# A change to a kernel

A Trainium2 kernel in Tile. Each change is traced through the code before it is run; then its result is given, and at the end why.

## The inputs

From the reference program:

~~~python
D_MODEL = 1024
BATCH = 1
SEQ = 1024
DEPTH = 1
DEC_BATCH = 8
DEC_SEQ = 1
PAST_LEN = 2048
PAGE_SIZE = 128
D_MIX = D_MODEL
D_RWKV = D_MIX // 2
D_ATTN = D_MIX - D_RWKV
HEAD_DIM = 64
H_RWKV = D_RWKV // HEAD_DIM
N_Q_HEADS = D_ATTN // HEAD_DIM
N_KV_HEADS = max(1, N_Q_HEADS // 4)
GQA_GROUP = N_Q_HEADS // N_KV_HEADS
D_KV = N_KV_HEADS * HEAD_DIM
D_DECAY_LORA = 32
D_AAA_LORA = 32
D_GATE_LORA = 96
D_SHIFT = 3 * D_RWKV + D_DECAY_LORA + D_AAA_LORA + D_GATE_LORA
D_IN_PROJ = D_SHIFT + D_ATTN + 2 * D_KV
WINDOW = 128
ATTN_BLOCK = 128
ROPE_DIM = HEAD_DIM // 4
ROPE_THETA = 500000.0
ATTN_SCALE = HEAD_DIM ** -0.5
D_FF = 4 * D_MODEL
RMS_EPS = 1e-6
LNX_EPS = 64e-5
NEG_INF = -1e30
kernel_name = 'hymba_rwkv7_swa_sink_decode_step'
_first_inputs = setup_inputs
~~~

The reference program's inputs, by name, type and shape:

~~~text
x_prompt: float32 [1, 1024, 1024]
x_sample: float32 [8, 1, 1024]
state_wkv: float32 [1, 8, 8, 64, 64]
state_shift: float32 [1, 8, 1, 1696]
cache_k_win: float32 [1, 8, 128, 2, 64]
cache_v_win: float32 [1, 8, 128, 2, 64]
norm_mix_w: float32 [1, 1024]
w_in: float32 [1, 1024, 2464]
mu_shift: float32 [1, 1696]
w0: float32 [1, 512]
w_decay_up: float32 [1, 32, 512]
a0: float32 [1, 512]
w_a_up: float32 [1, 32, 512]
w_g_up: float32 [1, 96, 512]
k_k: float32 [1, 512]
k_a: float32 [1, 512]
r_k: float32 [1, 8, 64]
ln_x_w: float32 [1, 512]
ln_x_b: float32 [1, 512]
q_norm_w: float32 [1, 64]
k_norm_w: float32 [1, 64]
sinks: float32 [1, 8]
w_out: float32 [1, 1024, 1024]
norm_ffn_w: float32 [1, 1024]
w_ffn_up: float32 [1, 1024, 4096]
w_ffn_down: float32 [1, 4096, 1024]
~~~

## The kernel

This version passes the check below. Parts that the changes do not touch are left out, as marked.

~~~python
import math
from contextlib import ExitStack
import numpy as np
import concourse.bacc as bacc
import concourse.bass as bass
import concourse.tile as tile
from concourse import mybir
from concourse.bass_utils import run_bass_kernel_spmd
F32 = mybir.dt.float32
F32R = mybir.dt.float32r
ALU = mybir.AluOpType
AF = mybir.ActivationFunctionType
AX = mybir.AxisListType
MUL, ADD, SUB, MAX, POW = ALU.mult, ALU.add, ALU.subtract, ALU.max, ALU.pow
NT = 1032
NP = 1024
NS = 8
QS = [(0, 256), (256, 256), (512, 256), (768, 264)]
OC = [(0, 512), (512, 256), (768, 264)]
WR, WH, SM = 4, 3, 3
CW = math.exp(-0.5)
RMS_EPS = 1e-6
LNX_EPS = 64e-5
NEG = -1e30
CST = {}
def _consts():
    parts, off = [], 0
    def add(name, a):
        nonlocal off
        a = np.asarray(a, np.float32)
        b = np.zeros((128, a.shape[1]), np.float32)
        b[: a.shape[0]] = a
        CST[name] = (off, a.shape[1])
        parts.append(b)
        off += a.shape[1]
# ... lines 36 to 59 left out
    for pt in range(128):
# ... lines 61 to 63 left out
def _rope_tables():
    inv = (500000.0 ** (-np.arange(8) * 0.125)).astype(np.float32)
    pos = np.concatenate([np.arange(NP), np.full(NS, 2048)]).astype(np.float32)
    ang = (inv[:, None] * pos[None]).astype(np.float32).astype(np.float64)
    c = np.ones((128, NT), np.float32)
    s = np.zeros((128, NT), np.float32)
    for r in range(128):
        if r % 64 < 16:
            c[r] = np.cos(ang[r % 8])
            s[r] = np.sin(ang[r % 8])
    return np.stack([c, s], 1)
PF = {}
def layout(inp):
# ... lines 77 to 80 left out
    def tiles(w):
        K, F = w.shape
        return w.reshape(2, K // 256, 128, F // 128, 128).transpose(3, 0, 2, 1, 4)
# ... lines 84 to 96 left out
    def add(name, v, rows=128):
        v = v.reshape(-1, rows)
        b = np.ones((v.shape[0], 128), np.float32)
        b[:, :rows] = v
        PF[name] = sum(c.shape[0] for c in cols)
        cols.append(b)
# ... lines 103 to 116 left out
    d["sinks_s"] = np.tile(g["sinks"][0], 8)[:, None]
# ... lines 118 to 122 left out
    def bhx(v):
        return np.broadcast_to(v.reshape(v.shape[0], 8, 1, 64), (8, 8, 2, 64)).reshape(128, 64)
    def half(v):
        return np.broadcast_to(v.reshape(v.shape[0], 8, 2, 32), (8, 8, 2, 32)).reshape(128, 32)
# ... lines 127 to 138 left out
OUTS = {
# ... lines 140 to 149 left out
def build(tc, A, stop=None):
    nc = tc.nc
    V, S, G, T, SP = nc.vector, nc.scalar, nc.gpsimd, nc.tensor, nc.sync
    PSUM = bass.MemoryType.PSUM
    es = ExitStack()
    def pool(name, side=None, space=None):
        kw = dict(reuse_waits="tile") if space is None else dict(space=space)
        if side:
            kw["side"] = side
        return tc.tile_pool(name=name, bufs=1, **kw)
    def act(out, in_, func=AF.Copy, **kw):
        S.activation(out=out, in_=in_, func=func, **kw)
    def tt(e, out, a, b, op):
        e.tensor_tensor(out=out, in0=a, in1=b, op=op)
    def ts(e, out, a, s1, op0, s2=None, op1=None):
        if op1 is None:
            e.tensor_scalar(out=out, in0=a, scalar1=s1, scalar2=None, op0=op0)
        else:
            e.tensor_scalar(out=out, in0=a, scalar1=s1, scalar2=s2, op0=op0, op1=op1)
    def stt(out, a, s, b, op0, op1):
        V.scalar_tensor_tensor(out=out, in0=a, scalar=s, in1=b, op0=op0, op1=op1)
    def mm(out, lhsT, rhs, start=True, stop=True):
        T.matmul(out, lhsT, rhs, start=start, stop=stop)
    def red(out, in_, op):
        V.tensor_reduce(out=out, in_=in_, op=op, axis=AX.X)
    def bc(ap, shape):
        return ap.to_broadcast(shape)
    PS = {}
    def psum_phase(name, bufs):
        if PS:
            PS["cm"].__exit__(None, None, None)
        cm = pool(name, space=PSUM)
        PS.update(cm=cm, p=cm.__enter__(), b=bufs)
    def pt(shape, tag, name):
        return PS["p"].tile(shape, F32, tag=tag, bufs=PS["b"][tag], name=name)
    def run(*streams):
        live = [(iter(gens), [], width) for gens, width in streams]
        while live:
            for st in list(live):
                src, active, width = st
                while len(active) < width:
                    g = next(src, None)
                    if g is None:
                        break
                    active.insert(0, g)
                for g in list(active):
                    if next(g, active) is active:
                        active.remove(g)
                if not active and len(active) < width:
                    g = next(src, None)
                    if g is None:
                        live.remove(st)
                    else:
                        active.append(g)
    const = es.enter_context(pool("const", "left"))
    dram = es.enter_context(pool("dram", space=bass.MemoryType.DRAM))
    wp = es.enter_context(pool("w", "left"))
    rwc = es.enter_context(pool("rwc", "right"))
    zone = ExitStack()
    hp = zone.enter_context(pool("h", "left"))
    ap_ = zone.enter_context(pool("attn", "left"))
    rws = ExitStack()
    xsp = rws.enter_context(pool("xs", "right"))
    rp = rws.enter_context(pool("rw", "right"))
    rf = rws.enter_context(pool("rwf", "right"))
    psum_phase("psA", {"d": 3, "a": 2, "z": 1, "c": 1, "y": 1})
    XT = {}
    def load_x(c):
        c0, n = QS[c]
        xt = hp.tile([128, 8, n], F32, tag="xt", bufs=1, name="xt")
        for k in range(0, 8, 2):
            SP.dma_start(xt[:, k:k + 2, :], A["xT"][:, k:k + 2, c0:c0 + n])
        XT[c] = xt
    load_x(0)
    ncst = sum(n for _, n in CST.values())
    cst = const.tile([128, ncst], F32, name="cst")
    SP.dma_start(cst, A["cst"])
    C = {k: cst[:, o:o + n] for k, (o, n) in CST.items()}
    ident = C["ident"]
    npf = PF["n"]
    pf = const.tile([128, npf], F32, name="pf")
    SP.dma_start(pf, A["pf"])
    def par(n, i=0):
        return pf[:, PF[n] + i:PF[n] + i + 1]
    pm = const.tile([128, 1], F32, name="pm")
    G.memset(pm, -0.5)
    mixd = dram.tile([128, 8, NT], F32, name="mixd")
    zscr = dram.tile([3, 8, 512], F32, name="zscr")
    lop = [0, 1, 1]
    def load_half(src, M=128):
        raw = wp.tile([128, 4, M], F32, tag="wr", bufs=WR, name="wraw")
        SP.dma_start(raw, src)
        hi = wp.tile([128, 4, M], F32R, tag="wh", bufs=WH, name="whi")
        act(hi, raw)
        lo = wp.tile([128, 4, M], F32R, tag="wl", bufs=WH, name="wlo")
        lop[0] += 1
        tt(G if lop[1] and lop[0] % 3 == 0 else V, lo, raw, hi.bitcast(F32), SUB)
        return hi, lo
    def mm3(ps, w, xh, xl):
        for k in range(8):
            hi, lo = w[k // 4]
            j = k % 4
            mm(ps, hi[:, j, :], xh[:, k, :], start=(k == 0), stop=False)
            mm(ps, hi[:, j, :], xl[:, k, :], start=False, stop=False)
            mm(ps, lo[:, j, :], xh[:, k, :], start=False, stop=(k == 7))
    def split(hi, lo, src, e=None):
        act(hi, src)
        tt(e or V, lo, src, hi.bitcast(F32), SUB)
    def rms_bcast(pl, ssq, n, name):
        nb = (n + 127) // 128
        pr = pt([128, nb], "d", "ps_" + name)
        for b in range(nb):
            mm(pr[:, b:b + 1], ssq[:, 128 * b:128 * b + 128], C["ones"])
        rs = pl.tile([128, 4], F32, tag="rs", bufs=2, name="rs_" + name)[:, :nb]
        ts(V, rs, pr, 1.0 / 1024, MUL, RMS_EPS, ADD)
        tt(G, rs, rs, bc(pm, [128, nb]), POW)
        pb = pt([128, n], "d", "pb_" + name)
        for b in range(nb):
            w = min(128, n - 128 * b)
            mm(pb[:, 128 * b:128 * b + w], bc(rs[:, b:b + 1], [128, 128]), ident[:, :w])
        return pb
    HH = [None, None]
    def hprep(c):
        c0, n = QS[c]
        if c not in XT:
            load_x(c)
        xt = XT[c]
        e = V if c == 0 else G
        ssq = hp.tile([128, 384], F32, tag="ssq", bufs=1, name="ssq")
        if n % 128:
            G.memset(ssq[:, n:384], 1.0)
        for k in range(8):
            if k == 0:
                act(ssq[:, :n], xt[:, k, :], AF.Square)
            else:
                sq = hp.tile([128, n], F32, tag="hf", bufs=3, name="sq")
                act(sq, xt[:, k, :], AF.Square)
                tt(e, ssq[:, :n], ssq[:, :n], sq, ADD)
        yield
        pb = rms_bcast(hp, ssq, n, f"m{c}")
        hi = hp.tile([128, 8, n], F32R, tag="hh", bufs=1, name="hh")
        lo = hp.tile([128, 8, n], F32R, tag="hl", bufs=1, name="hl")
        for k in range(8):
            hf = hp.tile([128, n], F32, tag="hf", bufs=3, name="hf")
            stt(hf, xt[:, k, :], par("norm_mix_w", k), pb, MUL, MUL)
            split(hi[:, k, :], lo[:, k, :], hf, G if k % 2 else V)
        HH[:] = [hi, lo]
        if c < 3:
            load_x(c + 1)
    def dense(src, M, c, consumer):
        n = QS[c][1]
        w = [load_half(src[i], M) for i in range(2)]
        ps = pt([M, n], "d", "ps_d")
        mm3(ps, w, *HH)
        r = consumer(c, n, ps)
        if r is not None:
            yield from r
        yield
    dv = rwc.tile([128, 14 + 4 * 6], F32, name="dv")
# ... lines 309 to 316 left out
    fp = rwc.tile([128, 4, 4], F32, name="fp")
# ... lines 318 to 326 left out
    wdec = rwc.tile([33, 512], F32, name="wdec")
    SP.dma_start(wdec, A["w_dec"])
    wga = rwc.tile([128, 512], F32, name="wga")
    SP.dma_start(wga, A["w_ga"])
    ssf = rwc.tile([128, 2, 8], F32, name="ssf")
    SP.dma_start(ssf, A["ssf"])
    ps9 = rwc.tile([128, 20, 9], F32, name="ps9")
    G.memset(ps9[:, 19, :], 0.0)
    mixs = rwc.tile([128, 8, 8], F32, name="mixs")
    pcol = rwc.tile([128, 14, 2], F32, name="pcol")
    qs = rwc.tile([128, 4, 8], F32, name="qs")
    qb = rwc.tile([128, 8, 8], F32, name="qb")
    G.memset(qb, 0.0)
    krs = rwc.tile([128, 8], F32, name="krs")
    sinks = rwc.tile([128, 8], F32, name="sinks")
    sinks_s = rwc.tile([64, 1], F32, name="sinks_s")
    SP.dma_start(sinks, A["sinks"])
    SP.dma_start(sinks_s, A["sinks_s"])
    def p9(i, P, rows, o):
        G.tensor_copy(ps9[:rows, i, 0:8], P[:rows, o:o + 8])
        G.tensor_copy(ps9[:rows, i, 8:9], P[:rows, o - 1:o])
    def shifted(rows, mui, dst_fn, i9):
        def consumer(c, n, ps):
            P = hp.tile([128, 1 + n], F32, tag="P", bufs=2, name="P")[:rows]
# ... lines 351 to 356 left out
            a = hp.tile([128, n], F32, tag="Pa", bufs=1, name="Pa")[:rows]
# ... lines 358 to 363 left out
    TW, GL, XQ = {}, {}, {}
    def lora(c):
        n = QS[c][1]
        tw = TW[c] = rwc.tile([33, n], F32, tag="tw", bufs=2, name="tw")
        gl = GL[c] = rwc.tile([128, n], F32, tag="gl", bufs=2, name="gl")
        G.memset(tw[32:33, :], 1.0)
        def dst(t, j, rows):
            def f(c, n, P, a, mu):
                m = min(n, 256)
                stt(t[:rows, :m], P[:, :m], mu, a[:, :m], MUL, ADD)
                if m < n:
                    stt(t[:rows, m:], ssf[:rows, j, :], mu, a[:, m:], MUL, ADD)
                if j == 0:
                    act(t[0:32, :], t[0:32, :], AF.Tanh)
                else:
                    act(t[0:96, :], t[0:96, :], AF.Tanh, scale=0.5)
                    ts(G, t[0:96, :], t[0:96, :], 0.5, MUL, 0.5, ADD)
            return f
        yield dense(A["w_wl"], 32, c, shifted(32, 0, dst(tw, 0, 32), 19))
        yield dense(A["w_in"][0], 128, c, shifted(128, 1, dst(gl, 1, 128), 18))
    def pair_tiles(c):
        yield from lora(c)
        xq = XQ[c] = xsp.tile([128, 12, 256], F32, tag="xq", bufs=2, name="xq")
        for p in range(4):
            for j in range(3):
                def dst(c, n, P, a, mu, j=j, p=p):
                    stt(xq[:, 3 * p + j, :], P[:, 0:256], mu, a[:, 0:256], MUL, ADD)
                yield dense(A["w_in"][1 + 3 * p + j], 128, c, shifted(128, 2 + 4 * j + p, dst, 4 * j + p))
    def ctile(name, bufs=2):
        return ap_.tile([128, 264], F32, tag=name, bufs=bufs, name=name)
    def head_rs(sq, n, name):
        nb = n // 128
        pr = pt([128, 3, 2], "d", "ps_" + name)
        for b in range(nb):
            mm(pr[:, b, :], sq[:, 128 * b:128 * b + 128], C["sel2"])
        rs = ap_.tile([128, 3, 2], F32, tag="hrs", bufs=2, name="hrs")
        ts(V, rs[:, :nb], pr[:, :nb], 1.0 / 64, MUL, RMS_EPS, ADD)
        if n % 128:
            mm(pr[:8, nb, :], sq[:, 128 * nb:128 * nb + 8], C["sel2"])
            G.memset(rs[:, nb, :], 1.0)
            ts(V, rs[:8, nb, :], pr[:8, nb, :], 1.0 / 64, MUL, RMS_EPS, ADD)
            nb += 1
        tt(G, rs[:, :nb], rs[:, :nb], bc(pm.unsqueeze(2), [128, nb, 2]), POW)
        return rs
    def bcast_rs(pb, rs, n):
        nb = (n + 127) // 128
        rep = ap_.tile([128, 3, 2, 64], F32, tag="rep", bufs=1, name="rep")
        V.tensor_copy(rep[:, :nb], bc(rs[:, :nb, :].unsqueeze(3), [128, nb, 2, 64]))
        for b in range(nb):
            w = min(128, n - 128 * b)
            mm(pb[:, 128 * b:128 * b + w], rep[:w, b].rearrange("p a b -> p (a b)"), ident[:w, :w])
    RT = {}
    def rope(out, xin, c, n):
        t1 = ctile("t1", 1)
        tt(G, t1[:, :n], xin, RT[c][:, 0, :n], MUL)
        ps = pt([128, n], "d", "ps_rope")
        mm(ps, C["rope"], xin)
        tt(V, out, ps, RT[c][:, 1, :n], MUL)
        tt(V, out, out, t1[:, :n], ADD)
    KR, KS, VT, QT = {}, {}, {}, {}
    def kcons(c, n, ps):
        c0 = QS[c][0]
        RT[c] = ap_.tile([128, 2, n], F32, tag="ropet", bufs=1, name="ropet")
        SP.dma_start(RT[c], A["ropet"][:, :, c0:c0 + n])
        sq, kw = ctile("qsq"), ctile("qw")
        act(sq[:, :n], ps, AF.Square)
        act(kw[:, :n], ps)
        if c == 3:
            p9(16, kw, 128, 256)
        kr = KR[c] = ap_.tile([128, 128 + n], F32, tag="kr", bufs=2, name="kr")
        ks = KS[c] = ap_.tile([128, 384], F32, tag="ks", bufs=2, name="ks")
        if c:
            G.tensor_copy(kr[:, 0:128], KR[c - 1][:, 256:384])
            G.tensor_copy(ks[:, 0:128], KS[c - 1][:, 256:384])
        yield
        rs = head_rs(sq, n, "krs")
        yield
        pb = pt([128, n], "d", "pb_k")
        bcast_rs(pb, rs, n)
        stt(kw[:, :n], kw[:, :n], par("k_w"), pb, MUL, MUL)
        yield
        rope(kr[:, 128:128 + n], kw[:, :n], c, n)
        act(ks[64:128, 128:384], kr[0:64, 128:384])
        act(ks[0:64, 128:384], kr[64:128, 128:384])
        if c == 3:
            G.tensor_copy(krs, kr[:, 384:392])
    def vcons(c, n, ps):
        vw = ctile("qw")
        act(vw[:, :n], ps)
        if c == 3:
            p9(17, vw, 128, 256)
        vt = VT[c] = ap_.tile([128, 2, 128], F32, tag="vt", bufs=3, name="vt")
        yield
        pv = pt([128, 2, 128], "d", "ps_v")
        for b in range(2):
            T.transpose(pv[:, b, :], vw[:, 128 * b:128 * b + 128], ident)
        V.tensor_copy(vt, pv)
    def qcons(qt):
        def consumer(c, n, ps):
            qr = ap_.tile([128, n], F32, tag=f"qr{qt}", bufs=1, name="qr")
            rs8 = ap_.tile([128, 2, 2], F32, tag=f"rs8{qt}", bufs=1, name="rs8")
            QT[qt] = qr, rs8
            sq, qw = ctile("qsq"), ctile("qw")
            act(sq[:, :n], ps, AF.Square)
            act(qw[:, :n], ps, AF.Copy, scale=par("q_w"))
            yield
            rope(qr, qw[:, :n], c, n)
            rs = head_rs(sq, n, "qrs")
            ts(G, rs8, rs[:, :2, :], 0.125, MUL, 0.0, ADD)
            if c == 3:
                yield
                rep = ap_.tile([128, 2, 64], F32, tag="reps", bufs=1, name="reps")
                V.tensor_copy(rep[:8], bc(rs[:8, 2, :].unsqueeze(2), [8, 2, 64]))
                pb = pt([128, 8], "d", "pb_q")
                mm(pb, rep[:8].rearrange("p a b -> p (a b)"), ident[:8, :8])
                tt(V, qs[:, qt, :], qr[:, 256:264], pb, MUL)
                for x in range(2):
                    o = 64 * (qt // 2)
                    G.tensor_copy(qb[o:o + 64, :, 2 * qt + x], qs[64 * x:64 * x + 64, qt, :])
        return consumer
    def kvq_tiles(c):
        yield dense(A["w_in"][17], 128, c, kcons)
        yield dense(A["w_in"][18], 128, c, vcons)
        for qt in range(4):
            yield dense(A["w_in"][13 + qt], 128, c, qcons(qt))
    def attn(c, qt):
        qr, rs8 = QT[qt]
        kv = qt // 2
        st = ap_.tile([128, 6, 2, 2], F32, tag="st", bufs=3, name="st")
        sms = []
        for x in range(2):
            src = (KR if x == kv else KS)[c]
            ps = pt([128, 2, 256], "d", "ps_s")
            for j in range(2):
                o = 128 if c == 0 and j == 0 else 0
                mm(ps[:, j, o:], qr[64 * x:64 * x + 64, 128 * j:128 * j + 128],
                   src[64 * x:64 * x + 64, 128 * j + o:128 * j + 256])
            sm = ap_.tile([128, 2, 256], F32, tag="sm", bufs=SM, name="sm")
            if c == 0:
                G.memset(sm[:, 0, :128], NEG)
                tt(V, sm[:, 0, 128:], ps[:, 0, 128:], C["amask"][:, 128:], ADD)
                tt(V, sm[:, 1, :], ps[:, 1, :], C["amask"], ADD)
            else:
                tt(V, sm, ps, bc(C["amask"].unsqueeze(1), [128, 2, 256]), ADD)
            red(st[:, 0, x, :], sm, MAX)
            sms.append(sm)
        yield
        sk = bc(sinks[:, 2 * qt:2 * qt + 2].unsqueeze(2), [128, 2, 2])
        r8 = rs8.rearrange("p n x -> p x n")
        tt(V, st[:, 0], st[:, 0], r8, MUL)
        tt(V, st[:, 0], st[:, 0], sk, MAX)
        ts(V, st[:, 1], st[:, 0], -1.0, MUL)
        tt(V, st[:, 2], sk, st[:, 0], SUB)
        act(st[:, 3], st[:, 2], AF.Exp)
        for x in range(2):
            for j in range(2):
                act(sms[x][:, j, :], sms[x][:, j, :], AF.Exp, scale=rs8[:, j, x:x + 1],
                    bias=st[:, 1, x, j:j + 1], accum_out=st[:, 4, x, j:j + 1])
        tt(V, st[:, 4], st[:, 4], st[:, 3], ADD)
        V.reciprocal(out=st[:, 5], in_=st[:, 4])
        for x in range(2):
            for j in range(2):
                ts(V, sms[x][:, j, :], sms[x][:, j, :], st[:, 5, x, j:j + 1], MUL)
        pTs = []
        for x in range(2):
            yield
            pp = pt([128, 2, 2, 128], "d", "ps_pt")
            pT = ap_.tile([128, 2, 2, 128], F32, tag="pT", bufs=2, name="pT")
            for j in range(2):
                for b in range(2):
                    if c + j + b > 0:
                        T.transpose(pp[:, j, b, :], sms[x][:, j, 128 * b:128 * b + 128], ident)
            if c == 0:
                act(pT[:, 0, 1, :], pp[:, 0, 1, :])
                act(pT[:, 1], pp[:, 1])
            else:
                act(pT, pp)
            pTs.append(pT)
        yield
        po = pt([128, 2, 128], "d", "ps_o")
        for x in range(2):
            for j in range(2):
                bs = [b for b in range(2) if c + j + b > 0]
                for b in bs:
                    jb = j + b - 1
                    vt = VT[c][:, jb] if jb >= 0 else VT[c - 1][:, 1]
                    mm(po[64 * x:64 * x + 64, j, :], vt[:, 64 * kv:64 * kv + 64],
                       pTs[x][:, j, b, :], start=(b == bs[0]), stop=(b == 1))
        ot = ap_.tile([128, 256], F32, tag="ot", bufs=1, name="ot")
        V.tensor_copy(ot, po.rearrange("p j t -> p (j t)"))
        SP.dma_start(mixd[:, 4 + qt, 256 * c:256 * c + 256], ot)
    FT = {"t": ([128, 512], 2), "ff": ([128, 2, 512], 1), "E1": ([128, 2, 4, 65], 1), "E2": ([128, 2, 4, 65], 1),
          "bk": ([128, 2, 4, 2, 64], 1), "Ms": ([128, 32, 32], 1), "Xs": ([128, 8, 32], 1), "xt": ([128, 8, 32], 1)}
    BT = {"T11": ([128, 8, 32], 1), "Z1": ([128, 8, 32], 1), "R0": ([128, 2, 64], 2), "Hs": ([128, 2, 64], 2),
          "ym": ([128, 3, 8], 1), "ty": ([128, 512], 2)}
    def ft(tag, name=None):
        pl, (sh, b) = (rf, FT[tag]) if tag in FT else (rp, BT[tag])
        return pl.tile(sh, F32, tag=tag, bufs=b, name=name or tag)
    def rtile(shape, tag):
        return rp.tile(shape, F32, tag=tag, bufs=1, name=tag)
    sets, Hst, hcur = [], [], [0, 0]
    def new_sets():
        for i in range(2):
            e = dict(AT=rtile([128, 2, 2, 4, 128], f"AT{i}"), BK=rtile([128, 2, 4, 128], f"BK{i}"),
                     UV=rtile([128, 2, 4, 2, 64], f"UV{i}"), ar=rtile([128, 2, 4, 2, 64], f"ar{i}"),
                     X=rtile([128, 2, 4, 64], f"X{i}"), bv=rtile([128, 2, 256], f"bv{i}"),
                     sc=rtile([128, 2, 5], f"sc{i}"), rs2=rtile([128, 2, 4], f"rs2{i}"),
                     ms=dram.tile([2, 2, 2, 4, 32, 32], F32, name=f"ms{i}"),
                     xd=dram.tile([2, 8, 4, 2, 2, 4, 32], F32, name=f"xd{i}"))
            G.memset(e["X"], 0.0)
            sets.append(e)
            Hst.append([rtile([128, 2, 64], f"H{i}_{j}") for j in range(2)])
# ... lines 576 to 578 left out
    def front(d):
        q, p0 = d // 2, 2 * (d % 2)
        e = sets[d % 2]
        tw, gl, xq = TW[q], GL[q], XQ[q]
        xr, xk, xv = [xq[:, 3 * p0 + j:3 * p0 + j + 4:3, :] for j in range(3)]
        U = [(u, p0 + u, slice(128 * (p0 + u), 128 * (p0 + u) + 128)) for u in range(2)]
# ... lines 585 to 648 left out
        Ms, Xs = ft("Ms"), ft("Xs")
# ... lines 650 to 657 left out
        BK, UV = e["BK"], e["UV"]
# ... lines 659 to 695 left out
    def back(d):
# ... lines 697 to 721 left out
        H = Hst[dd][hcur[dd] % 2]
# ... lines 723 to 728 left out
        py = pt([128, 2, 2, 2, 64], "y", "py")
        for c in range(4):
# ... lines 731 to 763 left out
            H = Hn
# ... lines 765 to 781 left out
        yield
        pyT = pt([128, 2, 2, 128], "z", "pyT")
        for u in range(2):
            for b in range(2):
                i = 4 * u + 2 * b
                T.transpose(pyT[:, u, b, :], yc[:, i:i + 2, :].rearrange("p h i -> p (h i)"), ident)
        o1 = ft("ty", "o1").rearrange("p (u t) -> p u t", u=2)
        b4 = lambda t: t.rearrange("p (b e t) -> p b e t", b=2, e=2)
        for u in range(2):
            lw = par("ln_x_w", p0 + u)
            stt(o1[0:64, u], pyT[0:64, u].rearrange("p b t -> p (b t)"), lw[0:64], bv[0:64, u], MUL, ADD)
            for e_ in range(2):
                stt(b4(o1[:, u])[64:128, :, e_], pyT[64:128, u, :, 64 - 64 * e_:128 - 64 * e_], lw[64:128],
                    b4(bv[:, u])[64:128, :, e_], MUL, ADD)
        yield
        pg = pt([128, 2, 256], "z", "pg")
        for u in range(2):
            p = p0 + u
            mm(pg[:, u], wga[0:96, 128 * p:128 * p + 128], GL[q][0:96, 0:256])
        for u in range(2):
            stt(o1[:, u], o1[:, u], par("ln_x_b", p0 + u), pg[:, u], ADD, MUL)
        SP.dma_start(mixd[:, p0:p0 + 2, t0:t0 + 256], o1)
    def rwkv(q):
        run(([front(2 * q)], 1))
        run(([front(2 * q + 1)], 1), ([back(2 * q)], 1))
        run(([back(2 * q + 1)], 1))
    def tails(sp):
        SP.dma_start(A["o_kws"][:, 0:127, :], A["ck"][:, 1:128, :])
        SP.dma_start(A["o_vws"][:, 0:127, :], A["cv"][:, 1:128, :])
        SP.dma_start(A["o_vwp"], VT[3][:, 1, :])
        kwt = sp.tile([128, 2, 128], F32, tag="p9t", bufs=1, name="kwt")
        ps = pt([128, 2, 128], "d", "ps_kw")
        T.transpose(ps[:, 0, :], KR[3][:, 256:384], ident)
        T.transpose(ps[:8, 1, :], krs, ident)
        V.tensor_copy(kwt[:, 0, :], ps[:, 0, :])
        V.tensor_copy(kwt[:8, 1, :], ps[:8, 1, :])
        SP.dma_start(A["o_kwp"], kwt[:, 0, :])
        SP.dma_start(A["o_kws"][:, 127, :], kwt[:8, 1, :])
    def decode(sp):
        kc = sp.tile([128, 8, 128], F32, tag="big", bufs=2, name="kc")
        vc = sp.tile([128, 8, 128], F32, tag="big", bufs=2, name="vc")
        SP.dma_start(kc[:, :, 0:127], A["ck_f"][:, :, 1:128])
        SP.dma_start(vc[0:127, :, :], A["cv_t"][1:128, :, :])
        G.tensor_copy(kc[:, :, 127], krs)
        ps = pt([9, 2, 128], "d", "ps_t9kv")
        for j in range(2):
            mm(ps[:, j, :], ps9[:, 16 + j, :], ident)
        kv9 = sp.tile([9, 2, 128], F32, name="kv9")
        V.tensor_copy(kv9, ps)
        SP.dma_start(A["o_vws"][:, 127, :], kv9[0:8, 1, :])
        vd = dram.tile([8, 128], F32, name="vd")
        SP.dma_start(vd, kv9[0:8, 1, :])
        SP.dma_start(vc[127:128, :, :], vd.unsqueeze(0))
        pss = pt([128, 64], "d", "ps_ss")
        for b in range(8):
            mm(pss[:, 8 * b:8 * b + 8], kc[:, b, :], qb[:, b, :])
        ss = sp.tile([128, 64], F32, name="ss")
        V.tensor_copy(ss, pss)
        psT = pt([64, 128], "d", "ps_sT")
        T.transpose(psT, ss, ident)
        sst = sp.tile([64, 8], F32, name="sst")
        red(sst[:, 0:1], psT, MAX)
        ts(V, sst[:, 0:1], sst[:, 0:1], 0.125, MUL)
        tt(V, sst[:, 0:1], sst[:, 0:1], sinks_s, MAX)
        ts(V, sst[:, 1:2], sst[:, 0:1], -1.0, MUL)
        tt(V, sst[:, 2:3], sinks_s, sst[:, 0:1], SUB)
        act(sst[:, 3:4], sst[:, 2:3], AF.Exp)
        sp_ = sp.tile([64, 128], F32, name="sp_")
        act(sp_, psT, AF.Exp, scale=0.125, bias=sst[:, 1:2], accum_out=sst[:, 4:5])
        tt(V, sst[:, 4:5], sst[:, 4:5], sst[:, 3:4], ADD)
        V.reciprocal(out=sst[:, 5:6], in_=sst[:, 4:5])
        ts(V, sp_, sp_, sst[:, 5:6], MUL)
        psP = pt([128, 64], "d", "ps_sP")
        T.transpose(psP, sp_, ident[:64, :64])
        spT = sp.tile([128, 64], F32, name="spT")
        V.tensor_copy(spT, psP)
        pso = pt([128, 8, 8], "d", "ps_so")
        for b in range(8):
            mm(pso[:, b, :], vc[:, b, :], spT[:, 8 * b:8 * b + 8])
        for kv in range(2):
            for x in range(2):
                V.tensor_copy(mixs[64 * x:64 * x + 64, 4 + 2 * kv:6 + 2 * kv, :],
                              pso[64 * kv:64 * kv + 64, :, 4 * kv + x:4 * kv + 4:2].rearrange("p b q -> p q b"))
    def sample(sp):
        tw, gl = TW[3], GL[3]
        s1 = sp.tile([128, 8, 64], F32, name="s1")
        SP.dma_start(s1, A["sp1"])
        s2 = sp.tile([128, 4, 32], F32, name="s2")
        SP.dma_start(s2, A["sp2"])
        pd = dram.tile([3, 8, 512], F32, name="pd")
        for j in (0, 1, 2, 4):
            p9t = sp.tile([9, 4, 128], F32, tag="p9t", bufs=1, name="p9t")
            i0 = 0 if j < 4 else 2
            ps = pt([9, 4, 128], "d", "ps_9")
            for i in range(i0, 4):
                mm(ps[:, i, :], ps9[:, 4 * j + i, :], ident)
            V.tensor_copy(p9t[:, i0:4, :], ps[:, i0:4, :])
            if j < 4:
                segs = [(0, 4, 0, 128, 512 * j)]
                SP.dma_start(pd[j], p9t[0:8].rearrange("b i f -> b (i f)"))
            else:
                segs = [(3, 1, 0, 32, 1536), (2, 1, 96, 128, 1568), (2, 1, 0, 96, 1600)]
            for i, n, a, b, o in segs:
                w = (b - a) * n
                SP.dma_start(A["o_shs"][:, o:o + w], p9t[0:8, i:i + n, a:b])
                SP.dma_start(A["o_shp"][:, o:o + w], p9t[8:9, i:i + n, a:b])
            yield
        sl = slice(256, 264)
        for j, (l, r) in enumerate([(tw[0:33, sl], wdec), (gl[96:128, sl], wga[96:128, :]), (gl[0:96, sl], wga[0:96, :])]):
            zt = sp.tile([9, 512], F32, tag="p9t", bufs=1, name="zt")[0:8]
            ps = pt([8, 512], "d", "ps_z")
            mm(ps, l, r)
            V.tensor_copy(zt, ps)
            SP.dma_start(zscr[j], zt)
            yield
        def rep(src, name):
            t = sp.tile([128, 64], F32, name=name)
            SP.dma_start(t, bc(src.rearrange("b (h f) -> (b h) f", f=64).unsqueeze(1), [64, 2, 64]))
            return t
        def hlf(src, name):
            t = sp.tile([128, 32], F32, name=name)
            SP.dma_start(t, src.rearrange("b (g f) -> (b g) f", f=32))
            return t
        r, k, z, a = rep(pd[0], "s_r"), rep(pd[1], "s_k"), rep(zscr[0], "s_z"), rep(zscr[1], "s_a")
        v, g = hlf(pd[2], "s_v"), hlf(zscr[2], "s_g")
        W = G
        def mixin(x, mu, prev):
            tt(W, prev, prev, x, SUB)
            tt(W, prev, prev, mu, MUL)
            tt(W, x, x, prev, ADD)
        mixin(r, s1[:, 0, :], s1[:, 2, :])
        mixin(k, s1[:, 1, :], s1[:, 3, :])
        mixin(v, s2[:, 0, :], s2[:, 1, :])
        yield
        act(z, z, AF.Tanh, scale=0.5)
        ts(V, z, z, 0.5 * CW, MUL, 0.5 * CW, ADD)
        act(z, z, AF.Exp, scale=-1.0)
        tt(W, a, a, s1[:, 7, :], ADD)
        act(a, a, AF.Tanh, scale=0.5)
        ts(V, a, a, 0.5, MUL, 0.5, ADD)
        kk = sp.tile([128, 64], F32, name="s_kk")
        tt(W, kk, k, s1[:, 4, :], MUL)
        q2 = sp.tile([128, 64], F32, name="s_q2")
        tt(W, q2, kk, kk, MUL)
        sc = sp.tile([128, 8], F32, name="s_sc")
# ... lines 927 to 930 left out
        kn = sp.tile([128, 64], F32, name="s_kn")
# ... lines 932 to 935 left out
        bvec = sp.tile([128, 64], F32, name="s_b")
        tt(W, bvec, kk, a, MUL)
        ts(V, kk, kk, -1.0, MUL)
        tt(W, q2, r, kn, MUL)
        tt(W, q2, q2, s1[:, 6, :], MUL)
        red(sc[:, 1:2], q2, ADD)
        yield
        sa = sp.tile([128, 32], F32, name="s_sa")
        y = sp.tile([128, 32], F32, name="s_y")
        IB = 4
        ov = lambda t: bc(t.unsqueeze(1), [128, IB, 64])
        oi = lambda t: bc(t.unsqueeze(2), [128, IB, 64])
        for hf in range(2):
            St = sp.tile([128, 16, 64], F32, tag="big", bufs=2, name="St")
            SP.dma_start(St.rearrange("p i j -> p (i j)"), A["state"][:, 1024 * hf:1024 * hf + 1024])
            for i in range(0, 16, IB):
                sl_ = slice(16 * hf + i, 16 * hf + i + IB)
                t3 = lambda: sp.tile([128, IB, 64], F32, tag="t3", bufs=3, name="s_t3")
                w1, w2, w3, w4 = t3(), t3(), t3(), t3()
                Sb = St[:, i:i + IB, :]
                tt(W, w1, Sb, ov(kk), MUL)
                red(sa[:, sl_], w1, ADD)
                tt(W, Sb, Sb, ov(z), MUL)
                tt(W, w2, oi(sa[:, sl_]), ov(bvec), MUL)
                tt(W, Sb, Sb, w2, ADD)
                tt(W, w3, oi(v[:, sl_]), ov(kn), MUL)
                tt(W, Sb, Sb, w3, ADD)
                tt(V, w4, Sb, ov(r), MUL)
                red(y[:, sl_], w4, ADD)
                yield
            SP.dma_start(A["o_wkvs"][:, 1024 * hf:1024 * hf + 1024], St.rearrange("p i j -> p (i j)"))
        red(sc[:, 2:3], y, ADD)
        ps = pt([128, 1], "d", "ps_m")
        mm(ps, C["pair2"], sc[:, 2:3])
        ts(V, sc[:, 3:4], ps, 1.0 / 64, MUL)
        ts(V, y, y, sc[:, 3:4], SUB)
        y2 = sp.tile([128, 32], F32, name="s_y2")
        tt(V, y2, y, y, MUL)
        red(sc[:, 4:5], y2, ADD)
        yield
        ps = pt([128, 1], "d", "ps_v2")
        mm(ps, C["pair2"], sc[:, 4:5])
        ts(V, sc[:, 5:6], ps, 1.0 / 64, MUL, LNX_EPS, ADD)
        tt(G, sc[:, 5:6], sc[:, 5:6], pm, POW)
        stt(y, y, sc[:, 5:6], s2[:, 2, :], MUL, MUL)
        tt(V, y, y, s2[:, 3, :], ADD)
        stt(y, v, sc[:, 1:2], y, MUL, ADD)
        tt(V, y, y, g, MUL)
        yield
        ps = pt([32, 128], "d", "ps_ys")
        T.transpose(ps, y, ident)
        pv = ps.rearrange("i (b k h x) -> i b k h x", b=8, k=4, h=2)
        for h in range(2):
            for x in range(2):
                o = 64 * h + 32 * x
                V.tensor_copy(mixs[o:o + 32, 0:4, :], pv[:, :, :, h, x].rearrange("i b k -> i k b"))
    run(([hprep(0)], 1))
    for c in range(4):
        run((pair_tiles(c), 1))
        if c == 0:
            new_sets()
        rwkv(c)
        run((kvq_tiles(c), 3))
        at = (attn(c, qt) for qt in range(4))
        if c < 3:
            run(([hprep(c + 1)], 1), (at, 2))
        else:
            run((at, 2))
    zt_ = ExitStack()
    sp = zt_.enter_context(pool("tl", "left"))
    tails(sp)
    zt_.close()
    zone.close()
    rws.close()
    bm = es.enter_context(pool("bm", "left"))
    ap2 = es.enter_context(pool("act", "left"))
    sps = ExitStack()
    sp = sps.enter_context(pool("smp", "right"))
    def mr_t(n, name):
        return bm.tile([128, 512], F32, tag="mr", bufs=3, name=name)[:, :n]
    ah, al, x1 = [], [], []
    for c, (c0, n) in enumerate(OC):
        ah.append(ap2.tile([128, 8, n], F32R, name=f"ah{c}"))
        al.append(ap2.tile([128, 8, n], F32R, name=f"al{c}"))
        x1.append(ap2.tile([128, 8, n], F32, name=f"x1_{c}"))
    def out_proj(c):
        c0, n = OC[c]
        mh, ml = ah[c], al[c]
        for k in range(8):
            mr = mr_t(n, "mr")
            m = min(n, NP - c0)
            SP.dma_start(mr[:, :m], mixd[:, k, c0:c0 + m])
            if m < n:
                G.tensor_copy(mr[:, m:], mixs[:, k, :])
            split(mh[:, k, :], ml[:, k, :], mr)
        xc = x1[c]
        SP.dma_start(xc, A["xT"][:, :, c0:c0 + n])
        ssq = bm.tile([128, 512], F32, tag="ssq", bufs=1, name="ssq2")
        if n % 128:
            G.memset(ssq[:, n:384], 1.0)
        yield
        for m in range(8):
            w = [load_half(A["w_out"][m, i]) for i in range(2)]
            ps = pt([128, n], "d", "ps_d")
            mm3(ps, w, mh, ml)
            tt(V, xc[:, m, :], ps, xc[:, m, :], ADD)
            if m == 0:
                act(ssq[:, :n], xc[:, m, :], AF.Square)
            else:
                s_ = bm.tile([128, 512], F32, tag="sqt", bufs=1, name="sqt")[:, :n]
                act(s_, xc[:, m, :], AF.Square)
                tt(V, ssq[:, :n], ssq[:, :n], s_, ADD)
            yield
        pb = rms_bcast(bm, ssq, n, f"f{c}")
        for k in range(8):
            hf = mr_t(n, "hf2")
            stt(hf, xc[:, k, :], par("norm_ffn_w", k), pb, MUL, MUL)
            split(ah[c][:, k, :], al[c][:, k, :], hf)
    decode(sp)
    run(([out_proj(0), out_proj(1)], 1), ([sample(sp)], 1))
    sps.close()
    lop[1] = 0
    if stop == "mix":
        for kt in range(8):
            SP.dma_start(A["o_y"][:, kt, 0:NP], mixd[:, kt, 0:NP])
        SP.dma_start(A["o_y"][:, :, NP:NT], mixs)
        PS["cm"].__exit__(None, None, None)
        es.close()
        return
    psum_phase("psC", {"d": 8})
    run(([out_proj(2)], 1))
    up = es.enter_context(pool("ffn", "right"))
    for g in range(8):
        us = []
        for f in range(4):
            w = [load_half(A["w_up"][4 * g + f, i]) for i in range(2)]
            uh = up.tile([128, NT], F32R, tag="uh", bufs=5, name="uh")
            ul = up.tile([128, NT], F32R, tag="ul", bufs=5, name="ul")
            for c, (c0, n) in enumerate(OC):
                ps = pt([128, n], "d", "ps_u")
                mm3(ps, w, ah[c], al[c])
                r_ = up.tile([128, 512], F32, tag="r", bufs=2, name="r_")[:, :n]
                act(r_, ps, AF.Relu)
                u_ = up.tile([128, 512], F32, tag="u", bufs=2, name="u_")[:, :n]
                stt(u_, ps, 0.0, r_, MAX, MUL)
                split(uh[:, c0:c0 + n], ul[:, c0:c0 + n], u_)
            us.append((uh, ul))
        for m in range(8):
            hi, lo = load_half(A["w_down"][g, m])
            for c, (c0, n) in enumerate(OC):
                ps = pt([128, n], "d", "ps_dn")
                for f in range(4):
                    uh, ul = us[f]
                    mm(ps, hi[:, f, :], uh[:, c0:c0 + n], start=(f == 0), stop=False)
                    mm(ps, hi[:, f, :], ul[:, c0:c0 + n], start=False, stop=False)
                    mm(ps, lo[:, f, :], uh[:, c0:c0 + n], start=False, stop=(f == 3))
                tt(V, x1[c][:, m, :], ps, x1[c][:, m, :], ADD)
                if g == 7:
                    SP.dma_start(A["o_y"][:, m, c0:c0 + n], x1[c][:, m, :])
    PS["cm"].__exit__(None, None, None)
    es.close()
def make(arrays, stop=None):
    nc = bacc.Bacc("TRN2", target_bir_lowering=False, num_devices=1)
    A = {}
    for n, a in arrays.items():
        A[n] = nc.dram_tensor("in_" + n, a.shape, F32, kind="ExternalInput").ap()
    for n, s in OUTS.items():
        A[n] = nc.dram_tensor(n, s, F32, kind="ExternalOutput").ap()
    with tile.TileContext(nc, schedule_with_timeline_sim=True) as tc:
        build(tc, A, stop)
    return nc
# ... lines 1107 to 1122 left out
def kernel(**inputs):
    arrays = layout(inputs)
    nc = make(arrays)
    res = run_bass_kernel_spmd(nc, [{"in_" + n: a for n, a in arrays.items()}], core_ids=[0])
    return collect(res.results[0])
~~~

## The check

Each version is built for the chip and then run in the instruction-level simulator with its race detector on. The run must end, and the outputs must be finite and agree with the reference within bounds. A version can fail by a data race, a semaphore race, a deadlock, NaN or inf, wrong values, a read of memory that it has not written, or a refusal by the build. The simulator fills memory that was never written with NaN and refuses most reads of bytes that still belong to an earlier tile. Tile gives a tile its slot at its first write; tiles of one tag take their slots in the order in which the code first writes them, while other ready work may be reordered; a deadlock over slots is found when the kernel is built.

## Change 1, to the kernel above

~~~diff
--- before.py
+++ after.py
@@ -212,7 +212,7 @@
     xsp = rws.enter_context(pool("xs", "right"))
     rp = rws.enter_context(pool("rw", "right"))
     rf = rws.enter_context(pool("rwf", "right"))
-    psum_phase("psA", {"d": 3, "a": 2, "z": 1, "c": 1, "y": 1})
+    psum_phase("psA", {"d": 2, "e": 1, "a": 2, "z": 1, "c": 1, "y": 1})
     XT = {}
     def load_x(c):
         c0, n = QS[c]
@@ -257,13 +257,13 @@
         tt(e or V, lo, src, hi.bitcast(F32), SUB)
     def rms_bcast(pl, ssq, n, name):
         nb = (n + 127) // 128
-        pr = pt([128, nb], "d", "ps_" + name)
+        pr = pt([128, nb], "e", "ps_" + name)
         for b in range(nb):
             mm(pr[:, b:b + 1], ssq[:, 128 * b:128 * b + 128], C["ones"])
         rs = pl.tile([128, 4], F32, tag="rs", bufs=2, name="rs_" + name)[:, :nb]
         ts(V, rs, pr, 1.0 / 1024, MUL, RMS_EPS, ADD)
         tt(G, rs, rs, bc(pm, [128, nb]), POW)
-        pb = pt([128, n], "d", "pb_" + name)
+        pb = pt([128, n], "e", "pb_" + name)
         for b in range(nb):
             w = min(128, n - 128 * b)
             mm(pb[:, 128 * b:128 * b + w], bc(rs[:, b:b + 1], [128, 128]), ident[:, :w])
@@ -393,7 +393,7 @@
         return ap_.tile([128, 264], F32, tag=name, bufs=bufs, name=name)
     def head_rs(sq, n, name):
         nb = n // 128
-        pr = pt([128, 3, 2], "d", "ps_" + name)
+        pr = pt([128, 3, 2], "e", "ps_" + name)
         for b in range(nb):
             mm(pr[:, b, :], sq[:, 128 * b:128 * b + 128], C["sel2"])
         rs = ap_.tile([128, 3, 2], F32, tag="hrs", bufs=2, name="hrs")
@@ -416,7 +416,7 @@
     def rope(out, xin, c, n):
         t1 = ctile("t1", 1)
         tt(G, t1[:, :n], xin, RT[c][:, 0, :n], MUL)
-        ps = pt([128, n], "d", "ps_rope")
+        ps = pt([128, n], "e", "ps_rope")
         mm(ps, C["rope"], xin)
         tt(V, out, ps, RT[c][:, 1, :n], MUL)
         tt(V, out, out, t1[:, :n], ADD)
@@ -438,7 +438,7 @@
         yield
         rs = head_rs(sq, n, "krs")
         yield
-        pb = pt([128, n], "d", "pb_k")
+        pb = pt([128, n], "e", "pb_k")
         bcast_rs(pb, rs, n)
         stt(kw[:, :n], kw[:, :n], par("k_w"), pb, MUL, MUL)
         yield
@@ -454,7 +454,7 @@
             p9(17, vw, 128, 256)
         vt = VT[c] = ap_.tile([128, 2, 128], F32, tag="vt", bufs=3, name="vt")
         yield
-        pv = pt([128, 2, 128], "d", "ps_v")
+        pv = pt([128, 2, 128], "e", "ps_v")
         for b in range(2):
             T.transpose(pv[:, b, :], vw[:, 128 * b:128 * b + 128], ident)
         V.tensor_copy(vt, pv)
@@ -474,7 +474,7 @@
                 yield
                 rep = ap_.tile([128, 2, 64], F32, tag="reps", bufs=1, name="reps")
                 V.tensor_copy(rep[:8], bc(rs[:8, 2, :].unsqueeze(2), [8, 2, 64]))
-                pb = pt([128, 8], "d", "pb_q")
+                pb = pt([128, 8], "e", "pb_q")
                 mm(pb, rep[:8].rearrange("p a b -> p (a b)"), ident[:8, :8])
                 tt(V, qs[:, qt, :], qr[:, 256:264], pb, MUL)
                 for x in range(2):
@@ -493,7 +493,7 @@
         sms = []
         for x in range(2):
             src = (KR if x == kv else KS)[c]
-            ps = pt([128, 2, 256], "d", "ps_s")
+            ps = pt([128, 2, 256], "e", "ps_s")
             for j in range(2):
                 o = 128 if c == 0 and j == 0 else 0
                 mm(ps[:, j, o:], qr[64 * x:64 * x + 64, 128 * j:128 * j + 128],
@@ -527,7 +527,7 @@
         pTs = []
         for x in range(2):
             yield
-            pp = pt([128, 2, 2, 128], "d", "ps_pt")
+            pp = pt([128, 2, 2, 128], "e", "ps_pt")
             pT = ap_.tile([128, 2, 2, 128], F32, tag="pT", bufs=2, name="pT")
             for j in range(2):
                 for b in range(2):
@@ -540,7 +540,7 @@
                 act(pT, pp)
             pTs.append(pT)
         yield
-        po = pt([128, 2, 128], "d", "ps_o")
+        po = pt([128, 2, 128], "e", "ps_o")
         for x in range(2):
             for j in range(2):
                 bs = [b for b in range(2) if c + j + b > 0]
@@ -810,7 +810,7 @@
         SP.dma_start(A["o_vws"][:, 0:127, :], A["cv"][:, 1:128, :])
         SP.dma_start(A["o_vwp"], VT[3][:, 1, :])
         kwt = sp.tile([128, 2, 128], F32, tag="p9t", bufs=1, name="kwt")
-        ps = pt([128, 2, 128], "d", "ps_kw")
+        ps = pt([128, 2, 128], "e", "ps_kw")
         T.transpose(ps[:, 0, :], KR[3][:, 256:384], ident)
         T.transpose(ps[:8, 1, :], krs, ident)
         V.tensor_copy(kwt[:, 0, :], ps[:, 0, :])
@@ -823,7 +823,7 @@
         SP.dma_start(kc[:, :, 0:127], A["ck_f"][:, :, 1:128])
         SP.dma_start(vc[0:127, :, :], A["cv_t"][1:128, :, :])
         G.tensor_copy(kc[:, :, 127], krs)
-        ps = pt([9, 2, 128], "d", "ps_t9kv")
+        ps = pt([9, 2, 128], "e", "ps_t9kv")
         for j in range(2):
             mm(ps[:, j, :], ps9[:, 16 + j, :], ident)
         kv9 = sp.tile([9, 2, 128], F32, name="kv9")
@@ -832,12 +832,12 @@
         vd = dram.tile([8, 128], F32, name="vd")
         SP.dma_start(vd, kv9[0:8, 1, :])
         SP.dma_start(vc[127:128, :, :], vd.unsqueeze(0))
-        pss = pt([128, 64], "d", "ps_ss")
+        pss = pt([128, 64], "e", "ps_ss")
         for b in range(8):
             mm(pss[:, 8 * b:8 * b + 8], kc[:, b, :], qb[:, b, :])
         ss = sp.tile([128, 64], F32, name="ss")
         V.tensor_copy(ss, pss)
-        psT = pt([64, 128], "d", "ps_sT")
+        psT = pt([64, 128], "e", "ps_sT")
         T.transpose(psT, ss, ident)
         sst = sp.tile([64, 8], F32, name="sst")
         red(sst[:, 0:1], psT, MAX)
@@ -851,11 +851,11 @@
         tt(V, sst[:, 4:5], sst[:, 4:5], sst[:, 3:4], ADD)
         V.reciprocal(out=sst[:, 5:6], in_=sst[:, 4:5])
         ts(V, sp_, sp_, sst[:, 5:6], MUL)
-        psP = pt([128, 64], "d", "ps_sP")
+        psP = pt([128, 64], "e", "ps_sP")
         T.transpose(psP, sp_, ident[:64, :64])
         spT = sp.tile([128, 64], F32, name="spT")
         V.tensor_copy(spT, psP)
-        pso = pt([128, 8, 8], "d", "ps_so")
+        pso = pt([128, 8, 8], "e", "ps_so")
         for b in range(8):
             mm(pso[:, b, :], vc[:, b, :], spT[:, 8 * b:8 * b + 8])
         for kv in range(2):
@@ -872,7 +872,7 @@
         for j in (0, 1, 2, 4):
             p9t = sp.tile([9, 4, 128], F32, tag="p9t", bufs=1, name="p9t")
             i0 = 0 if j < 4 else 2
-            ps = pt([9, 4, 128], "d", "ps_9")
+            ps = pt([9, 4, 128], "e", "ps_9")
             for i in range(i0, 4):
                 mm(ps[:, i, :], ps9[:, 4 * j + i, :], ident)
             V.tensor_copy(p9t[:, i0:4, :], ps[:, i0:4, :])
@@ -889,7 +889,7 @@
         sl = slice(256, 264)
         for j, (l, r) in enumerate([(tw[0:33, sl], wdec), (gl[96:128, sl], wga[96:128, :]), (gl[0:96, sl], wga[0:96, :])]):
             zt = sp.tile([9, 512], F32, tag="p9t", bufs=1, name="zt")[0:8]
-            ps = pt([8, 512], "d", "ps_z")
+            ps = pt([8, 512], "e", "ps_z")
             mm(ps, l, r)
             V.tensor_copy(zt, ps)
             SP.dma_start(zscr[j], zt)
@@ -965,7 +965,7 @@
                 yield
             SP.dma_start(A["o_wkvs"][:, 1024 * hf:1024 * hf + 1024], St.rearrange("p i j -> p (i j)"))
         red(sc[:, 2:3], y, ADD)
-        ps = pt([128, 1], "d", "ps_m")
+        ps = pt([128, 1], "e", "ps_m")
         mm(ps, C["pair2"], sc[:, 2:3])
         ts(V, sc[:, 3:4], ps, 1.0 / 64, MUL)
         ts(V, y, y, sc[:, 3:4], SUB)
@@ -973,7 +973,7 @@
         tt(V, y2, y, y, MUL)
         red(sc[:, 4:5], y2, ADD)
         yield
-        ps = pt([128, 1], "d", "ps_v2")
+        ps = pt([128, 1], "e", "ps_v2")
         mm(ps, C["pair2"], sc[:, 4:5])
         ts(V, sc[:, 5:6], ps, 1.0 / 64, MUL, LNX_EPS, ADD)
         tt(G, sc[:, 5:6], sc[:, 5:6], pm, POW)
@@ -982,23 +982,24 @@
         stt(y, v, sc[:, 1:2], y, MUL, ADD)
         tt(V, y, y, g, MUL)
         yield
-        ps = pt([32, 128], "d", "ps_ys")
+        ps = pt([32, 128], "e", "ps_ys")
         T.transpose(ps, y, ident)
         pv = ps.rearrange("i (b k h x) -> i b k h x", b=8, k=4, h=2)
         for h in range(2):
             for x in range(2):
                 o = 64 * h + 32 * x
                 V.tensor_copy(mixs[o:o + 32, 0:4, :], pv[:, :, :, h, x].rearrange("i b k -> i k b"))
-    run(([hprep(0)], 1))
+    def rw_tiles(c):
+        yield hprep(c)
+        yield from pair_tiles(c)
+    run((rw_tiles(0), 1))
+    new_sets()
     for c in range(4):
-        run((pair_tiles(c), 1))
-        if c == 0:
-            new_sets()
         rwkv(c)
         run((kvq_tiles(c), 3))
         at = (attn(c, qt) for qt in range(4))
         if c < 3:
-            run(([hprep(c + 1)], 1), (at, 2))
+            run((rw_tiles(c + 1), 1), (at, 2))
         else:
             run((at, 2))
     zt_ = ExitStack()
@@ -1062,7 +1063,7 @@
         PS["cm"].__exit__(None, None, None)
         es.close()
         return
-    psum_phase("psC", {"d": 8})
+    psum_phase("psC", {"d": 6, "e": 2})
     run(([out_proj(2)], 1))
     up = es.enter_context(pool("ffn", "right"))
     for g in range(8):
~~~

### Trace

1. Hunks in order.
- `psum_phase("psA", ...)`: tag `d` goes from 3 slots to 2, and a new tag `e` gets 1.
- `rms_bcast`: `pr` and `pb` move to `e`.
- `head_rs`, `rope`, `kcons` (`pb_k`), `vcons` (`ps_v`), `qcons` (`pb_q`): PSUM tiles move to `e`.
- `attn`: `ps_s`, `ps_pt`, `ps_o` move to `e`.
- `tails`, `decode`, `sample`: PSUM tiles move to `e`.
- Driver: `rw_tiles(c)` yields `hprep(c)`, then `pair_tiles(c)`. It runs beside `attn(c-1)`, and `new_sets()` follows the first run.
- `psC`: `d` 8 becomes `d` 6, `e` 2.

2. Banks. In psA, 2+1+2+1+1+1 = 8, and in psC 6+2 = 8. The Trainium skill's PSUM page gives 8 banks of 2 KiB per partition. The largest moved tiles, `[128, 2, 256]` and `[128, 2, 2, 128]` in F32, take 2048 bytes, which is one bank each. Space closes.

3. Do the remaining `d` users fit two slots? `dense` writes `ps_d` and its consumer follows. `kcons`, `vcons` and `qcons` read `ps` with `act` before their first yield, so a `d` slot frees early. `shifted` is partly left out, so its read is not fully visible. `front` and `back` have left-out lines, and nothing is concluded about their tags.

4. Does `rms_bcast` work with one `e` slot? `pr` is read by `ts(V, rs, pr, ...)`. `pb` is first written by matmuls that need `rs` after the POW, so `pr` is already read. `pb` is then read by eight `stt` with no yield in between. Taken alone it closes.

5. Does the new driver give `pair_tiles(c+1)` the right `HH`? The stream has width 1. `hprep(c+1)` needs two `next` calls; the second sets `HH[:] = [hi, lo]` and ends. Only then does `run` call `next(src)`, which enters `lora(c+1)`. `dense` evaluates `*HH` when it runs, after that assignment. `xq`, `tw` and `gl` have `bufs=2`; index c+1 takes the slot of c-1, whose `rwkv(c-1)` is already written in the code. `attn(c)` reads none of these. `new_sets()` still precedes `rwkv(0)`. The order of producers closes.

6. Now `attn` with one `e` slot, traced at c = 0. In `run`, stream `at` has width 2, and `while len(active) < width` fills both places before any step: g0 (qt 0) is inserted, then g1 (qt 1) at position 0, so active = [g1, g0].
Round 1 steps g1 to its first yield, then g0 to its first yield. Each does, for x = 0 and 1: `ps = pt([128, 2, 256], "e", "ps_s")`, matmuls, `sm = ap_.tile(..., tag="sm", bufs=SM)`, then adds that read `ps` and write `sm`.
First writes of `sm` in code order are g1x0, g1x1, g0x0, g0x1: four tiles. `WR, WH, SM = 4, 3, 3` gives three slots.

7. Question: what frees a slot for the fourth `sm`? All four are kept in `sms` and used after the yield: by `act(... AF.Exp ...)`, by the normalising `ts`, and last by `T.transpose(pp[:, j, b, :], sms[x][...], ident)`. The earliest release is that of sm(g1x0), once its transposes into `pp` are done. sm(g1x1) and the g0 tile are also released only by transposes into later `pp` tiles.

8. Where does that `pp` come in the order of tag `e`? Round 1 makes ps(g1x0), ps(g1x1), ps(g0x0), ps(g0x1). In round 2 g1 and g0 do the softmax and reach the yield at the head of `for x in range(2)`, with no PSUM tile. `hprep(1)`, stepped first in the round, makes its `pr` and `pb` in `e` there. Round 3 makes pp(g1, x=0). So ps(g0x1), pr and pb all precede it, and with `"e": 1` each must be released before the next gets the slot.

9. Follow the slots.
- ps(g1x0): added into sm slot 0, released.
- ps(g1x1): into sm slot 1, released.
- ps(g0x0): into sm slot 2, released.
- ps(g0x1): its matmuls write the only `e` bank. Its readers are `tt(V, sm[:, 0, 128:], ps...)` and `tt(V, sm[:, 1, :], ps...)`, with `G.memset(sm[:, 0, :128], NEG)` as the first write of that `sm`. All need an `sm` slot.
- sm(g0x1) needs sm(g1x0) released, hence the transposes into pp(g1, x=0).
- pp(g1, x=0) needs the `e` bank, still held by ps(g0x1).

The cycle is ps(g0x1) → sm(g0x1) → sm(g1x0) → pp(g1x0) → ps(g0x1).

10. Can reordering break it? The softmax of g1 can run early, but the transposes cannot enter `e` ahead of ps(g0x1), since tiles of one tag are first written in code order. No other `sm` slot frees sooner. `st` has `bufs=3` for two live tiles, so it plays no part.
Before the change the same fourth `ps_s` waited too, but `d` had three banks. ps(g0x1) held one, and `pr`, `pb` and `pp` passed through the others. That explains how three `sm` slots sufficed for four tiles.

11. Remaining places, briefly. In `decode`, `pss` is copied before `psT`, and `psT` is read by `red` and the Exp before `psP`. In `sample` and `tails`, each `e` tile is drained before the next one and no yield falls between. `kcons`, `vcons` and `qcons` also drain each `e` tile before yielding. In `psC`, `e` has two slots and only `rms_bcast` uses it. No further fault appears in the printed lines.

12. Weighing: the one finding is the circular wait between the single `e` bank and the three `sm` slots. It is met in the first `attn` run at c = 0 and does not depend on timing, because both orders are fixed by the code. The rest of the change traces clean. The forecast is that no schedule can place these tiles, so the build finds a deadlock over slots.

Verdict before the run: it deadlocks (chance of passing: 4 in 100).

### Result

The version deadlocked.

~~~text
DeadlockException: Deadlock detected!
Tile sm_2118 (needed by I-2119, InstMemset from kernel.py::503) is waiting for a slot of tag 'sm' (without tag= or offset=, a tile's tag is its name) of pool 'attn' (bufs=3); all of that tag's slots are held by sm_2093, sm_2101, sm_2110.
Tile xt_2166 (needed by I-2167, InstDMACopy from kernel.py::221) is waiting for a slot of tag 'xt' (without tag= or offset=, a tile's tag is its name) of pool 'h' (bufs=1); all of that tag's slots are held by xt_197.
Tile tw_6427 (needed by I-6429, InstMemset from kernel.py::369) is waiting for a slot of tag 'tw' (without tag= or offset=, a tile's tag is its name) of pool 'rwc' (bufs=2); all of that tag's slots are held by tw_2171, tw_4300.
Tile whi_2285 (needed by I-2286, InstActivation from kernel.py::161) is waiting for a slot of tag 'wh' of pool 'w' (bufs=3); all of that tag's slots are held by whi_2206, whi_2212, whi_2279.
Tile ropet_6117 (needed by I-6118, InstDMACopy from kernel.py::427) is waiting for a slot of tag 'ropet' (without tag= or offset=, a tile's tag is its name) of pool 'attn' (bufs=1); all of that tag's slots are held by ropet_3988.
Tile wraw_2472 (needed by I-2473, InstDMACopy from kernel.py::241) is waiting for a slot of tag 'wr' of pool 'w' (bufs=4); all of that tag's slots are held by wraw_2283, wraw_2378, wraw_2384, wraw_2466.
Tile ps_m1_2123 (needed by I-2124, InstMatmult from kernel.py::172) is waiting for a slot of tag 'e' of pool 'psA' (bufs=1); all of that tag's slots are held by ps_s_2115.
Tile Xs_3382 (needed by I-3383, InstDMACopy from kernel.py::650) is waiting for a slot of tag 'Xs' (without tag= or offset=, a tile's tag is its name) of pool 'rwf' (bufs=1); all of that tag's slots are held by Xs_3069.
If the tiles on a line above must be live at the same time, raise bufs= for their tag or give some of them another tag.
  line 1126, in kernel: nc = make(arrays)
  line 1105, in make: with tile.TileContext(nc, schedule_with_timeline_sim=True) as tc:
~~~

## Trying a fix

Step 9 found it: `sm_2118` waits on three held `sm` slots, `ps_s_2115` holds the single `e` bank, and `ps_m1_2123` queues behind it. The transposes need a bank outside that queue: tag `z`, idle during `attn`, keeps `ps_pt` off `d` too.

~~~diff
--- before.py
+++ after.py
@@ -528,5 +528,5 @@
         for x in range(2):
             yield
-            pp = pt([128, 2, 2, 128], "e", "ps_pt")
+            pp = pt([128, 2, 2, 128], "z", "ps_pt")
             pT = ap_.tile([128, 2, 2, 128], F32, tag="pT", bufs=2, name="pT")
             for j in range(2):
~~~

`pp` can now free the first `sm`, so the fourth drains `ps_s`. A second circle also opens: with two `pT` slots, `po` on `e` can start its x = 0 matmuls while the next `pp` holds `z`, which frees a `pT`. Banks stay at eight. The risk is a left-out `z` user in `front` or `back`, but `rwkv` is written wholly outside the `attn` runs. Two `d` banks remain less tested, so passing is likely, not sure. Chance of passing: 86 in 100.

The patched version passed the check.

The run confirms that the `sm` ring is gone with `ps_pt` on `z`; the patched version was not run on a chip. The patch cures the fault for the check and keeps the overlap of `attn` with `rw_tiles`. It gives up only one line of the move to `e`: `ps_pt` now shares the bank of `pyT` and `pg`. By reading, four `sm` and four `pT` slots would also do, if SBUF has room; that was not run.

## Why change 1 failed

The rule comes from the statement of the check: tiles of one tag are first written in code order, so a tile that cannot be emptied stops all later ones of its tag once it holds the last bank. Before the change these tiles used `d` with three banks, and a blocked one left others free. The other lines of the message are likely consequences.

On a chip. The build stops while the instructions are being ordered, so no program exists and nothing reaches a chip.

The trace in hindsight. Steps 6 to 9 decided it and hold: the interleaving [g1, g0], four `sm` tiles against three slots, and `pr`, `pb` and `pp` queued behind ps(g0x1).

Step 3 left the left-out lines of `shifted`, `front` and `back` open. The pass of the patched version settles that two `d` slots are enough for its build and check, with `(at, 2)` kept.

The trace missed a second ring, found by reading and not shown in the message, so step 11's "No further fault appears in the printed lines" and step 12's "The rest of the change traces clean" are too strong. The code order is pp(g1x0), pp(g0x0), pp(g1x1), pp(g0x1), and then the two `po`. `pT` has `bufs=2`, and its first two tiles are released only by the `po` matmuls. With all of them on `e`, pp(g1x1) would hold the single bank while it waits for a third `pT` slot, and `po` would wait for that bank. The patched version removes this ring too, because `po` no longer queues behind `pp`; that this ring would have stopped the build was not run by itself.

To carry over. When tiles are moved to another tag, or a tag gets fewer slots, check in code order whether a tile whose reader waits for a slot of a full tag can hold the last slot needed by the later tile whose use would free that tag. Count the live tiles over all interleaved generators, not per generator.
